# A change to a kernel

A Trainium2 kernel in raw Bass. Each change is traced through the code before it is run; then its result is given, and at the end why.

## The inputs

From the reference program:

~~~python
D_MODEL = 1024
BATCH = 1
SEQ = 256
DEPTH = 1
HEAD_DIM = 64
DIL_GROUPS = ((128, 1), (512, 4), (2048, 16))
N_DIL_GROUPS = 3
A_HEADS_PER_GROUP = 4
A_HEADS = N_DIL_GROUPS * A_HEADS_PER_GROUP
A_WIDTH = A_HEADS * HEAD_DIM
A_OUT = A_HEADS_PER_GROUP * HEAD_DIM
SB_HEADS = 8
SB_WIDTH = SB_HEADS * HEAD_DIM
BLOCK = 128
ROPE_THETA = 10000.0
MEM_LEN = 256
X_HEADS = 4
X_HEAD_DIM = 128
X_WIDTH = X_HEADS * X_HEAD_DIM
D_FF = ((8 * D_MODEL // 3 + 127) // 128) * 128
CONV_WIDTH = 3
EPS = 1e-6
IN_COLS = 3 * A_WIDTH + 3 * SB_WIDTH + 2 * D_MODEL
DEPTH_2 = 2
CHUNK = 64
D_POOL = D_MODEL // 4
POOL_WINDOWS = (2, 4, 8, 16)
N_POOL_GROUPS = len(POOL_WINDOWS)
POOL_GROUP = D_POOL // N_POOL_GROUPS
D_GMLP = 3 * D_MODEL // 8
GMLP_HEADS = 4
GMLP_HEAD_DIM = D_GMLP // GMLP_HEADS
GMLP_BLOCK = 128
D_CONV = D_MODEL - D_POOL - D_GMLP
CONV_WIDTH_2 = 31
D_MIX = D_POOL + D_GMLP + D_CONV
D_IN = D_POOL + 2 * D_GMLP + 2 * D_CONV
D_FF_2 = 2816
N_EXPERTS = 8
TOP_K = 2
def setup_inputs(seed=0):
    out = dict(first_inputs(seed))
    for name, value in second_inputs(seed + 1).items():
        if name != "x":
            out[name + "_2"] = value
    return out
def setup_inputs(seed=0):
    import zlib
    import numpy as np
    out = dict(_drawn_inputs(seed))
    spreads = {}
    factors = {'b_gate': 8.0,
     'ln_x_g': 4.219,
     'ln_mem_g': 7.967,
     'ln_ffn_g': 6.452,
     'conv_b': 8.0,
     'gm_norm_g_2': 3.542,
     'conv_ln_b_2': 3.648,
     'conv_pw_b_2': 2.989}
    for name, (base, spread) in spreads.items():
        noise = np.random.default_rng([zlib.crc32(name.encode()), seed]).standard_normal(out[name].shape)
        drawn = base * np.exp(spread * noise) if base else spread * noise
        out[name] = __import__('jax').numpy.asarray(drawn.astype(out[name].dtype))
    for name, factor in factors.items():
        out[name] = (out[name] * factor).astype(out[name].dtype)
    return out
~~~

## The kernel

This version passes the check below. Parts that the changes do not touch are left out, as marked.

~~~python
from contextlib import ExitStack
import numpy as np
import concourse.bass as bass
from concourse import mybir
F = mybir.dt.float32
FR = mybir.dt.float32r
I32 = mybir.dt.int32
ALU = mybir.AluOpType
ACT = mybir.ActivationFunctionType
AX = mybir.AxisListType.X
CAP = 128
NEG = -1.0e30
EPS = 1e-6
# ... lines 14 to 20 stand in the diff
    PCOL[_name] = _n
    _n += _k
NPRM = _n
# ... lines 24 to 26 left out
CCOL = {}
# ... lines 28 to 32 left out
def shape_constants(cap):
# ... lines 34 to 49 left out
        for b, (tb, sb) in enumerate(((0, 0), (1, 0), (1, 1))):
# ... lines 51 to 57 left out
    band = np.zeros((128, 4, 384))
# ... lines 59 to 66 left out
    c["iota"] = np.tile(np.where(p < cap, p, -5000)[None, :], (128, 1))
# ... lines 68 to 70 left out
    c["eidx"] = np.tile(e[None, :] * 1.0, (128, 1))
    return np.concatenate([np.asarray(c[n], np.float32).reshape(128, k) for n, k in CONSTS], axis=1)
class Queue:
    def __init__(self, sem):
        self.sem, self.n, self.items, self.seen = sem, 0, [], {}
    def wait(self, *waits):
# ... lines 77 to 85 left out
    def op(self, fn, *waits, inc=True):
        self.wait(*waits)
# ... lines 88 to 105 left out
class Count:
    def __init__(self, sem):
        self.sem, self.n = sem, 0
# ... lines 109 to 112 left out
    def __init__(self, banks):
        self.aps, self.free, self.order, self.at = banks, [[] for _ in banks], list(range(len(banks))), 0
    def use(self, order):
        self.order, self.at = list(order), 0
    def take(self):
        b = self.order[self.at % len(self.order)]
        self.at += 1
        return b
def program(nc, x, mem, consts, w, out, cap):
    ctx = ExitStack()
    with ctx:
        def sem(name):
            return ctx.enter_context(nc.semaphore(name))
        def at(name, shape, off, dt=F):
            n = int(np.prod(shape[1:])) * 4
            assert off + n <= nc.sbuf_usable_end, (name, off, n)
            return nc.alloc_sbuf_tensor_at(name, shape, dt, offset=off)
        arena = nc.sbuf_bytes_remaining() if callable(nc.sbuf_bytes_remaining) else nc.sbuf_bytes_remaining
        base = nc.sbuf_usable_end - arena
        base += -base % 32
        KB = 1024
# ... lines 134 to 138 left out
        X = at("X", [128, 2, 1024], b0)
        RAH = at("RAH", [128, 2048], b0 + 8 * KB, FR)
        RAL = at("RAL", [128, 2048], b0 + 16 * KB, FR)
        RBH = at("RBH", [128, 2048], b0 + 24 * KB, FR)
        RBL = at("RBL", [128, 2048], b0 + 32 * KB, FR)
        b0 += 40 * KB
        cb = at("cb", [128, 256], b0)
        prm = at("prm", [128, 512], b0 + KB)
        sm = at("sm", [128, 256], b0 + 3 * KB)
        ph = b0 + 4 * KB
        ident, ones = cb[:, 0:128], cb[:, 128:256]
        banks = [ctx.enter_context(nc.psum_tensor(f"bank{i}", [128, 512], F)) for i in range(8)]
        ps = Banks(banks)
        pe, act, dve, pool, sp = (Queue(sem(n)) for n in ("s_pe", "s_act", "s_dve", "s_pool", "s_sp"))
        engines = [pe, act, dve, pool]
        def fence():
            toks = [q.now() for q in engines]
            for q in engines:
                q.wait(*[t for t in toks if t[1]])
# ... lines 158 to 160 left out
        def load(dst, src, *waits, eng=None):
# ... lines 162 to 166 left out
            q.wait(before if before[1] else None, *waits)
            q.items.append(lambda e: e.dma_start(dst, src).then_inc(c.sem, 16))
# ... lines 169 to 172 left out
        def add(key, ap, k0, kc, n0, n):
            plan.append((key, rows(ap, k0, kc, n0, n), kc, n))
# ... lines 175 to 243 left out
        class Weights:
            def __init__(self):
                self.slots = [(r, Count(sem(f"s_raw{i}")), []) for i, r in enumerate(raw)]
# ... lines 247 to 256 left out
            def grow(self, tensors, fenced):
                for i, r in enumerate(tensors):
                    self.slots.append((r, Count(sem(f"s_rawx{len(self.slots)}")), list(fenced)))
# ... lines 260 to 304 left out
            def release(self, n, tok):
                self.released[n] = [tok]
            def ahead(self, depth=2):
                while self.split <= min(self.taken + depth, self.limit - 1):
                    self.do_split()
        sp.dma_inc = {}
        def pcol(name, i):
            c = PCOL[name] + i
            return prm[:, c:c + 1]
# ... lines 314 to 319 left out
                def f(e):
                    for q, (a, b) in enumerate(kcs):
                        last = product(e, q, a, b)
                    return last
# ... lines 324 to 342 left out
        nAH, nAL, nBH, nBL = k8(RAH), k8(RAL), k8(RBH), k8(RBL)
# ... lines 344 to 352 left out
        norm_r = []
# ... lines 354 to 381 left out
        def stat(q, slot, tb):
            return sm[:, 32 * q + slot + tb:32 * q + slot + tb + 1]
# ... lines 384 to 410 left out
                def f(e, b=b, k=k):
                    for tb in range(2):
                        last = e.transpose(banks[b][:, tb * 128:tb * 128 + 128],
                                           scr[:, tb, k * 128:(k + 1) * 128], ident)
                    return last
# ... lines 416 to 421 left out
        def norm_T(src, scr, gname, g0, H, L, slot, *waits):
            ts = norm_rows(src, scr, slot, *waits)
            got = norm_cols(scr, ts, gname, g0, H, L, *waits)
            W.ahead(1)
            return got
# ... lines 427 to 429 left out
        M = at("M", [128, 2, 1024], ph + 60 * KB)
        junkM = at("junkM", [128, 2, 1024], base + 48 * KB + 40 * KB + 24 * KB)
        scr = at("scr", [128, 2, 1024], ph)
# ... lines 433 to 448 left out
        loads = param_loads(PARAMS[:2], 0, act)
        W = Weights()
# ... lines 451 to 459 left out
        def cload(t, first, last, eng=None):
            c0, c1_ = CCOL[first][0], sum(CCOL[last])
            return [load(t[:, 0:c1_ - c0], consts[:, c0:c1_], eng=eng)]
        c1 = at("c1", [128, 128 + 128 + 256 + 256 + 1152 + 384], ph + 50 * KB)
# ... lines 464 to 470 left out
        ts = norm_rows(X, scr, 0, lx, late=first_params)
        nx, tn = norm_cols(scr, ts, "ln_mix_g", 0, nAH, nAL, tprm)
        def other_params():
            b = ps.take()
            def f(e):
                for i in range(4):
                    last = e.transpose(banks[b][:, i * 128:(i + 1) * 128], stage[:, i, :], ident)
                return last
# ... lines 479 to 484 left out
        qB = at("qB", [128, 4, 256], ph + 18 * KB)
# ... lines 486 to 491 left out
        yTH = at("yTH", [128, 6, 256], ph + 60 * KB, FR)
        yTL = at("yTL", [128, 6, 256], ph + 66 * KB, FR)
        all8 = [(k, k) for k in range(8)]
        def evac(dst, src, *waits, eng=act):
            if eng is act:
                return act.op(lambda e: e.activation(dst, src, ACT.Copy), *waits)
            return dve.op(lambda e: e.tensor_copy(dst, src), *waits)
# ... lines 499 to 548 left out
        def put(dstf, toks):
            def g(tb, src, t):
                toks.append(evac(dstf(tb), src, t))
                return toks[-1]
            return g
        for _ in v_proj("va", 512, put(lambda tb: vA[:, tb, 0:512], va_t), nAH, nAL, nx):
            pass
        rope_finish()
        Wt = W.take("va2")
        for tb in range(2):
# ... lines 559 to 592 left out
        def attn_a():
# ... lines 594 to 596 left out
            for i in range(len(its) + 2):
                if i < len(its):
                    j, tb = its[i]
                    W_ = 128 * (tb + 1)
                    S = SC[i % 2]
# ... lines 602 to 721 left out
                        def f(e, b=b, l=l, n=n):
                            e.matmul(banks[b][:, 0:384], suf, l[:, n:n + 384], start=True, stop=False)
                            return e.matmul(banks[b][:, 128:256], ones, l[:, n + 256:n + 384], start=False,
                                            stop=True)
# ... lines 726 to 770 left out
        n1 = {}
        mixH, mixL = nBH, nBL
# ... lines 773 to 776 left out
        Wt = W.take("bra")
# ... lines 778 to 784 left out
        for s in range(4):
# ... lines 786 to 802 left out
            tm_ = dve.op(lambda e, pr=pr: e.tensor_tensor(pr[0], pr[0], pr[1], ALU.add), d)
            h, l = mixH[:, 2 * s:2 * s + 2, :], mixL[:, 2 * s:2 * s + 2, :]
            v = pr[0].rearrange("p (m n) -> p m n", m=2)
            ta = act.op(lambda e, h=h, v=v: e.activation(h, v, ACT.Copy), tm_, mixf)
# ... lines 807 to 809 left out
        def down_banks():
            ps.use(range(4, 8))
        def down(Wt, nH, nL, kcs, start, stop, *waits, by=None, acc=(0, 1, 2, 3)):
            got = []
            for i, b in enumerate(acc):
                half = i % 2
                got.append(tstat(Wt, banks[b][:, :], nH, nL, i // 2, kcs, (512 * half, 512 * half + 512),
                                 start, stop, ps.free[b] if start else None, *waits, by=by))
            return got
        def add_down(t, acc=(0, 1, 2, 3)):
            done = ([], [])
            for i, b in enumerate(acc):
                half = i % 2
                xs = X[:, i // 2, 512 * half:512 * half + 512]
                done[i // 2].append(dve.op(lambda e, xs=xs, b=b: e.tensor_tensor(xs, xs, banks[b][:, :],
# ... lines 825 to 848 stand in the diff
        mixd = [mixed[2], mixed[3]]
        for i in range(4 + 2):
            if i < 4:
                b = ps.take()
                def f(e, b=b, i=i):
                    for tb in range(2):
                        last = e.matmul(banks[b][:, 256 * tb:256 * tb + 256], qB[:, i, tb * 128:tb * 128 + 128],
                                        kX[:, i, :], start=True, stop=True)
                    return last
                t = pe.op(f, q_t[i], xk_t[i], ps.free[b])
                S = SC[i % 2]
# ... lines 860 to 865 left out
                ta = [act.op(lambda e, b=b, S=S, tb=tb, mx=mx, zz=zz: e.activation(
# ... lines 867 to 887 left out
            if i >= 2:
                q = i - 2
                b = ps.take()
                def f(e, b=b, q=q):
                    for mb in range(2):
                        last = e.matmul(banks[b][:, 0:256], vX[:, mb, q * 128:(q + 1) * 128],
                                        PT[q % 2][:, 256 * mb:256 * mb + 256], start=(mb == 0), stop=(mb == 1))
                    return last
                t = pe.op(f, st[("e", q)], xv_t, ps.free[b])
                st[("v", q)] = t
                g = split_from_psum(yTH[:, q, :], yTL[:, q, :], banks[b][:, 0:256], t)
                ps.free[b] = g
# ... lines 900 to 911 stand in the diff
        yg = at("yg", [128, 2, 384], ph + 18 * KB)
        gmrow = at("gmrow", [128, 384], ph + 21 * KB)
        wsr = at("wsr", [128, 4, 128], ph + 23 * KB)
        wsT = at("wsT", [128, 4, 128], ph + 25 * KB)
        pww = at("pww", [128, 3, 384], ph + 27 * KB)
        plw = at("plw", [128, 2, 64], ph + 32 * KB)
        band = at("band", [128, 4, 384], ph + 50 * KB)
        hc = at("hc", [128, 3, 288], ph + 35 * KB)
# ... lines 920 to 923 left out
        sgc = at("sgc", [128, 3, 256], ph + 56 * KB)
        py = at("py", [128, 2, 256], ph + 59 * KB)
        at_rows = at("at_rows", [128, 2, 256], ph + 61 * KB)
        diag = at("diag", [128, 31, 128], base + 112 * KB)
        rt = at("rt", [128, 8, 8], ph + 72 * KB)
        rtH = at("rtH", [128, 8, 8], ph + 72 * KB + 256, FR)
        rtL = at("rtL", [128, 8, 8], ph + 72 * KB + 512, FR)
        c2 = at("c2", [128, 328], ph + 73 * KB)
        def row_load(dst, vec, n, *waits):
            return load(dst, vec.rearrange("(a n) -> a n", a=1).broadcast_to([128, n]), *waits)
        def layer_loads(l, *waits):
            a = [row_load(gmrow[:, :], w["gm_norm_g_2"][l], 384, *waits),
                 load(wsr[:, :, :], w["gm_ws_2"][l].rearrange("h i j -> i h j"), *waits),
                 load(pww[:, :, :], w["conv_pw_w_2"][l].rearrange("(c p) n -> p c n", p=128), *waits)]
            for q in range(2):
# ... lines 939 to 993 stand in the diff
                            ev[1] = dve.op(lambda e, G=G, V=V, Y=Y: e.tensor_tensor(
                                Y[:, :, :], G[:, :, :], V[:, :, :], ALU.mult), last, ev[0], gfree[i % 2])
# ... lines 996 to 998 left out
                    ta = act.op(lambda e, h=h, yf=yf: e.activation(h, yf, ACT.Copy), ev[1], hfree[i % 4])
                    tl = dve.op(lambda e, h=h, l=l, yf=yf: e.tensor_tensor(l, yf, h.bitcast(F), ALU.subtract), ta)
                    gfree[i % 2] = [ta, tl]
                    hT[i] = ([ta, tl], h.rearrange("p (m t) -> p m t", m=2), l.rearrange("p (m t) -> p m t", m=2))
# ... lines 1003 to 1031 stand in the diff
            def tap(u, k):
                return hc[:, u, 2 + k:258 + k], prm[:, dwc + u + 3 * k:dwc + u + 3 * k + 1]
            def taps():
# ... lines 1035 to 1045 left out
                        tc[u] = t[u]
                        yield
            dve_taps = taps()
# ... lines 1049 to 1089 stand in the diff
            cat = {}
            pooled = []
            for m in range(2):
# ... lines 1093 to 1107 left out
                def f(e, b=b, tb=tb):
                    for h in range(4):
                        last = e.matmul(banks[b][:, 96 * h:96 * h + 96], wsT[:, h, :],
                                        vn[:, tb, 96 * h:96 * h + 96], start=True, stop=True)
                    return last
# ... lines 1113 to 1121 left out
            def f(e, b=b):
                for k in range(31):
                    last = e.matmul(banks[b][:, 0:256], diag[:, k, :], hc[:, 0, 2 + k:258 + k],
                                    start=(k == 0), stop=(k == 30))
                return last
# ... lines 1127 to 1133 left out
                def f(e, b=b, m=m):
                    for q in range(2):
                        last = e.matmul(banks[b][64 * q:64 * q + 64, 0:256], plw[64 * q:64 * q + 64, m, :],
                                        py[64 * q:64 * q + 64, m, :], start=True, stop=True)
                    return last
# ... lines 1139 to 1156 left out
                def f(e):
                    for u in range(3):
                        last = e.matmul(banks[b][:, 0:256], ones, src[:, u, :], start=(u == 0), stop=(u == 2))
                    return last
# ... lines 1161 to 1193 left out
            def f(e, b=b):
                for tb in range(2):
                    last = e.matmul(banks[b][:, 128 * tb:128 * tb + 128], ones, rs[:, tb, 0:128],
                                    start=True, stop=True)
                return last
            t = pe.op(f, t, ps.free[b])
            rstd = banks[b][:, 0:256]
            ts = []
            for u in range(3):
                t1 = dve.op(lambda e, u=u: e.tensor_tensor(dd[:, u, :], dd[:, u, :], rstd, ALU.mult), t)
                ts.append(act.op(lambda e, u=u: e.activation(sq[:, u, :], dd[:, u, :], ACT.Silu,
                                                             bias=pcol("conv_ln_b_2", 3 * l + u),
                                                             scale=pcol("conv_ln_g_2", 3 * l + u)), t1))
# ... lines 1207 to 1211 left out
            for u in range(3):
# ... lines 1213 to 1226 left out
                cat[5 + u] = [ta_, tl]
            if l == 1:
# ... lines 1229 to 1287 stand in the diff
        Pm = [at(f"Pm{i}", [128, 2, 128], ph + 18 * KB + KB * i, FR) for i in range(2)]
        Pt = [at(f"Pt{i}", [128, 256], ph + 20 * KB + KB * i, FR) for i in range(2)]
        hTH = [at(f"hTH{i}", [128, 512], ph + 22 * KB + 4 * KB * i, FR) for i in range(2)]
        hTL = [at(f"hTL{i}", [128, 512], ph + 24 * KB + 4 * KB * i, FR) for i in range(2)]
        yH = at("yH", [128, 1024], ph + 30 * KB, FR)
        yL = at("yL", [128, 1024], ph + 34 * KB, FR)
        sg = [at(f"sg{i}", [128, 512], ph + 38 * KB + 4 * KB * i) for i in range(2)]
# ... lines 1295 to 1301 stand in the diff
        def f(e, b=b):
            for k in range(8):
                last = mm3(e, banks[b][0:8, 0:256], rtH[:, k, :], rtL[:, k, :], nBH[:, k, :], nBL[:, k, :],
                           k == 0, k == 7)
            return last
# ... lines 1307 to 1310 left out
        ps.free[b] = [t]
        trow = scale_rows(scr, None, tx, lg, tn)
        b = ps.take()
        def f(e, b=b):
            for tb in range(2):
                last = e.transpose(banks[b][:, 8 * tb:8 * tb + 8], lgT[0:8, 128 * tb:128 * tb + 128],
                                   ident[0:8, 0:8])
            return last
# ... lines 1319 to 1322 left out
        L = rr[:, 0:16].rearrange("p (t e) -> p t e", t=2)
        gate = rr[:, 16:32].rearrange("p (t e) -> p t e", t=2)
        sel = rr[:, 32:48].rearrange("p (t e) -> p t e", t=2)
        pos = rr[:, 48:64].rearrange("p (t e) -> p t e", t=2)
        num = rr[:, 64:72]
        A4 = rr[:, 128:256].rearrange("p (t e j) -> p t e j", t=2, e=8)
# ... lines 1329 to 1336 stand in the diff
        t1 = dve.op(lambda e: e.tensor_tensor(A4, lj, le, ALU.is_gt), t)
        t2 = dve.op(lambda e: e.tensor_tensor(B4, lj, le, ALU.is_equal), t)
# ... lines 1339 to 1350 left out
        tp = pe.op(f, tsel, lc2, ps.free[b])
# ... lines 1352 to 1364 left out
        ps.free[b] = [t]
# ... lines 1366 to 1376 left out
        misc.free = ps.free
        misc.use([2, 3])
        def experts(jobs, posof, gateof, ready0):
            chunks = [(j, i) for j in range(jobs) for i in range(7)]
            st = {}
            gfree = {}
# ... lines 1383 to 1392 left out
                def f(e):
                    for tb in range(2):
                        last = e.transpose(banks[b][:, 128 * tb:128 * tb + 128], p[:, tb, :].bitcast(F), ident)
                    return last
# ... lines 1397 to 1523 left out
        tx = experts(8, lambda j, tb: pos[:, tb, j:j + 1], lambda j, tb: gate[:, tb, j:j + 1], [tpos, tgate])
# ... lines 1525 to 1531 left out
        W.limit = len(plan)
# ... lines 1533 to 1557 left out
        sp.wait(tjobs)
# ... lines 1559 to 1566 left out
        def branch(q, inner, n0, n1, dmas):
            def f(e):
# ... lines 1569 to 1573 left out
                with e.Else():
                    if n1 > n0:
                        e.wait_ge(q.sem, n0)
                        e.sem_inc(q.sem, n1 - n0)
# ... lines 1578 to 1587 left out
        junk = at("junk", [128, 2, 1024], ph + 22 * KB)
        t = scale_rows(X, 6, tx, tx2, lgf, junk=junk)
        s_out = Count(sem("s_out"))
        for tb in range(2):
# ... lines 1592 to 1636 left out
~~~

## The check

Each version is built for the chip and then run in the instruction-level simulator with its race detector on. The run must end, and the outputs must be finite and agree with the reference within bounds. A version can fail by a data race, a semaphore race, a deadlock, NaN or inf, wrong values, a read of memory that it has not written, or a refusal by the build. The simulator fills memory that was never written with NaN and refuses most reads of bytes that still belong to an earlier tile. The race detector takes semaphore waits and drains, with what follows from them, as order. Queue order serves between TensorE's matmuls and transposes, except in the row-tile case below; on another engine it does not order a compute instruction's write after an earlier compute instruction's read, whatever the distance. It also counts as data races, when nothing orders them, two engines on one PSUM bank and 32-partition quadrant, reads included; two matmuls from different row tiles of one tiling mode into one bank and quadrant; and two Pool instructions in which different Q7 cores both read or both write the same 16 partitions, the cores being counted from each operand's start partition. A wait on an engine's compute instruction covers its earlier compute instructions. Most reads of SBUF or PSUM bytes last written under another tensor's name are refused, padding included.

## Change 1, to the kernel above

~~~diff
--- before.py
+++ after.py
@@ -14,7 +14,7 @@
 PARAMS = [("ln_mix_g", 8), ("ln_mem_g", 8), ("ln_x_g", 8), ("ln_ffn_g", 8), ("b_gate", 16),
           ("conv_b", 44), ("conv_w", 132), ("norm1_g_2", 16), ("norm2_g_2", 16), ("pool_scale_2", 4),
           ("conv_dw_w_2", 186), ("conv_dw_b_2", 6), ("conv_ln_g_2", 6), ("conv_ln_b_2", 6),
-          ("conv_pw_b_2", 6), ("gm_b_2", 8)]
+          ("conv_pw_b_2", 6), ("gm_b_2", 8), ("ln_f_g", 8)]
 PCOL = {}
 _n = 0
 for _name, _k in PARAMS:
@@ -825,24 +825,133 @@
                                                                                  ALU.add), t[i]))
                 ps.free[b] = [done[i // 2][-1]]
             return done
+        class Rows:
+            def __init__(self, slot):
+                self.slot, self.last = slot, {}
+            def added(self, i, t):
+                tb, h = i // 2, i % 2
+                self.last[i] = act.op(lambda e: e.activation(
+                    scr[:, tb, 512 * h:512 * h + 512], X[:, tb, 512 * h:512 * h + 512], ACT.Square,
+                    accum_out=stat(3 + h, self.slot, tb)), t)
+            def half_sums(self, slot, last, eps):
+                t = []
+                for tb in range(2):
+                    c0, c1, d = (stat(q, slot, tb) for q in (3, 4, 5))
+                    t.append(dve.op(lambda e, c0=c0: e.tensor_scalar(c0, c0, -0.5 / 1024, -0.5 * eps, ALU.mult,
+                                                                     ALU.add), last[2 * tb]))
+                for tb in range(2):
+                    c0, c1, d = (stat(q, slot, tb) for q in (3, 4, 5))
+                    t[tb] = dve.op(lambda e, c0=c0, c1=c1, d=d: e.scalar_tensor_tensor(
+                        d, c1, -0.5 / 1024, c0, ALU.mult, ALU.add), t[tb], last[2 * tb + 1])
+                return t
+            def finish(self, tpe):
+                t = newton([[stat(q, self.slot, tb) for q in (0, 5, 6)] for tb in range(2)],
+                           self.half_sums(self.slot, self.last, EPS))
+                return sm[:, self.slot:self.slot + 2], t
+        class Lazy:
+            def __init__(self, gcol, H, L, rows, home):
+                self.gcol, self.H, self.L, self.rows = gcol, H, L, rows
+                self.R = at(f"R{len(norm_r)}", [128, 256], home)
+                self.D = at(f"D{len(norm_r)}", [128, 2, 128], home + KB)
+                norm_r.append(None)
+                self.n = [None] * 8
+            def turn(self, k, b):
+                def f(e):
+                    for tb in range(2):
+                        last = e.transpose(banks[b][:, tb * 128:tb * 128 + 128],
+                                           X[:, tb, k * 128:(k + 1) * 128], ident)
+                    return last
+                self.tp = pe.op(f, self.tx[0][k // 4], self.tx[1][k // 4], ps.free[b])
+                return self.tp
+            def split(self, k, b, t):
+                self.n[k] = split_from_psum(self.H[:, k, :], self.L[:, k, :], banks[b][:, 0:256], t,
+                                            scale=self.gcol(k))
+                ps.free[b] = self.n[k]
+            def last_slab(self, Wt, nH, nL, kcs, *waits, by=None, acc=(0, 1, 2, 3), spare=(4, 5, 6, 7)):
+                self.tx = ([None, None], [None, None])
+                self.acc, self.spare = acc, spare
+                def bank(i):
+                    h = i % 2
+                    return tstat(Wt, banks[acc[i]][:, :], nH, nL, i // 2, kcs, (512 * h, 512 * h + 512),
+                                 False, True, *waits, by=by)
+                def add(i, t):
+                    xs = X[:, i // 2, 512 * (i % 2):512 * (i % 2) + 512]
+                    d = dve.op(lambda e: e.tensor_tensor(xs, xs, banks[acc[i]][:, :], ALU.add), t)
+                    ps.free[acc[i]] = [d]
+                    self.tx[i // 2][i % 2] = d
+                    return d
+                d0 = add(0, bank(0))
+                self.rows.added(0, d0)
+                d2 = add(2, bank(2))
+                d1 = add(1, bank(1))
+                t = [self.turn(k, spare[k]) for k in range(4)]
+                t3 = bank(3)
+                W.release(Wt[3], t3)
+                for k in range(4):
+                    self.split(k, spare[k], t[k])
+                d3 = add(3, t3)
+                self.rows.added(2, d2)
+                self.rows.added(1, d1)
+                self.rows.added(3, d3)
+            def later(self):
+                t = [self.turn(4 + k, b) for k, b in enumerate(self.spare)]
+                for k, b in enumerate(self.spare):
+                    self.split(4 + k, b, t[k])
+                self.r, self.tr = self.rows.finish(self.tp)
+                norm_r.append((self.r, self.tr))
+            def first_pair(self, Wt, bk):
+                nH, nL = self.H, self.L
+                for m in range(2):
+                    wstat(Wt, banks[bk[m]][:, 0:256], nH, nL, m, all8[:4], True, False, ps.free[bk[m]], by=self.n)
+                self.later()
+                tt = [wstat(Wt, banks[bk[m]][:, 0:256], nH, nL, m, all8[4:], False, True, by=self.n)
+                      for m in range(2)]
+                W.release(Wt[3], tt[1])
+                return tt
+            def spread(self):
+                R, D, r = self.R, self.D, self.r
+                td = [dve.op(lambda e, tb=tb: e.tensor_scalar(D[:, tb, :], ident, r[:, tb:tb + 1], None, ALU.mult),
+                             self.tr[tb]) for tb in range(2)]
+                b = ps.take()
+                def f(e):
+                    for tb in range(2):
+                        last = e.matmul(banks[b][:, 128 * tb:128 * tb + 128], ones, D[:, tb, :],
+                                        start=True, stop=True)
+                    return last
+                t = pe.op(f, td, ps.free[b])
+                self.tR = act.op(lambda e: e.activation(R[:, :], banks[b][:, 0:256], ACT.Copy), t)
+                ps.free[b] = [self.tR]
+            def second_pair(self, Wt, bk):
+                tt = [wstat(Wt, banks[bk[0]][:, 0:256], self.H, self.L, 0, all8, True, True, ps.free[bk[0]], by=self.n)]
+                self.spread()
+                tt.append(wstat(Wt, banks[bk[1]][:, 0:256], self.H, self.L, 1, all8, True, True, ps.free[bk[1]],
+                                by=self.n))
+                W.release(Wt[3], tt[1])
+                return tt
+            def scaled(self, dst, src, *waits):
+                return dve.op(lambda e: e.tensor_tensor(dst, src, self.R[:, :], ALU.mult), self.tR, *waits)
+        def gain(name, g0):
+            return lambda k: pcol(name, g0 + k)
         acc_wo = (4, 6, 5, 7)
+        lz = Lazy(gain("ln_x_g", 0), nAH, nAL, Rows(0), ph + 50 * KB)
         for s in range(4):
-            Wt = W.take("wo", 1 if s == 3 else 2)
-            t = down(Wt, mixH, mixL, [(0, 2 * s), (1, 2 * s + 1)], s == 0, s == 3, by=n1, acc=acc_wo)
-            W.release(Wt[3], t[3])
-        tx = add_down(t, acc_wo)
+            Wt = W.take("wo")
+            kcs = [(0, 2 * s), (1, 2 * s + 1)]
+            if s < 3:
+                t = down(Wt, mixH, mixL, kcs, s == 0, False, by=n1, acc=acc_wo)
+                W.release(Wt[3], t[3])
+            else:
+                lz.last_slab(Wt, mixH, mixL, kcs, by=n1, acc=acc_wo, spare=(0, 1, 2, 3))
+        ps.use([4, 5, 6, 7, 0, 1, 2, 3])
+        q_t = {}
+        tt = []
+        bk = [ps.take() for _ in range(4)]
+        tt += lz.first_pair(W.take("xq", 1), bk[0:2])
+        tt += lz.second_pair(W.take("xq", 1), bk[2:4])
+        for u in range(4):
+            q_t[u] = lz.scaled(qB[:, u, :], banks[bk[u]][:, 0:256], tt[u])
+            ps.free[bk[u]] = [q_t[u]]
         ps.use(range(8))
-        n2, tn = norm_T(X, scr, "ln_x_g", 0, nAH, nAL, 0, tx)
-        q_t = {}
-        for s in range(2):
-            Wt = W.take("xq")
-            for m in range(2):
-                u = 2 * s + m
-                b = ps.take()
-                t = wstat(Wt, banks[b][:, 0:256], nAH, nAL, m, all8, True, True, ps.free[b], by=n2)
-                q_t[u] = evac(qB[:, u, :], banks[b][:, 0:256], t)
-                ps.free[b] = [q_t[u]]
-            W.release(Wt[3], t)
         st = {}
         XS = 128.0 ** -0.5
         o_t = []
@@ -900,12 +1009,15 @@
                 o_t.append(g)
         down_banks()
         for s in range(2):
-            Wt = W.take("xo", 1 + (s < 1))
-            t = down(Wt, yTH, yTL, [(0, 2 * s), (1, 2 * s + 1)], s == 0, s == 1, by=o_t)
-            W.release(Wt[3], t[3])
-        tx = add_down(t)
-        ps.use(range(8))
-        n3, tn = norm_T(X, scr, "ln_ffn_g", 0, nAH, nAL, 0, tx)
+            Wt = W.take("xo")
+            kcs = [(0, 2 * s), (1, 2 * s + 1)]
+            if s < 1:
+                t = down(Wt, yTH, yTL, kcs, True, False, by=o_t)
+                W.release(Wt[3], t[3])
+            else:
+                lz = Lazy(gain("ln_ffn_g", 0), nAH, nAL, Rows(0), ph + 43 * KB)
+                lz.last_slab(Wt, yTH, yTL, kcs, by=o_t)
+        tx = lz.tx
         grow = at("grow", [128, 1024], ph + 8 * KB)
         vn = at("vn", [128, 2, 384], ph + 12 * KB)
         uu = at("uu", [128, 2, 384], ph + 15 * KB)
@@ -939,55 +1051,72 @@
                 a.append(load(plw[64 * q:64 * q + 64, :, :],
                               w["pool_w_2"][l].rearrange("(c q) i j -> q i c j", q=2)[q], *waits))
             return a
-        lg = row_load(grow[:, :], w["ln_f_g"], 1024, tx)
-        lcn = cload(band[:, :, :].rearrange("p g t -> p (g t)"), "band", "band")
         hz = pool.op(lambda e: e.memset(hc[:, :, 0:32], 0.0), tx)
-        ll = layer_loads(0, tx)
+        got = {}
+        def first_loads():
+            got["grow"] = row_load(grow[:, :], w["ln_f_g"], 1024, tx)
+            got["band"] = cload(band[:, :, :].rearrange("p g t -> p (g t)"), "band", "band")
+            got["layer"] = layer_loads(0, tx)
+        up = [[at(f"up{q}{m}", [128, 256], ph + (39 + 2 * q + m) * KB) for m in range(2)] for q in range(2)]
         fb = [at(f"fb{i}", [128, 2, 256], ph + 60 * KB + 2 * KB * i) for i in range(6)]
         CW = PCOL["conv_w"]
-        def ffn(ndy, conv):
-            down_banks()
+        def ffn(lz, conv, nxt, loads):
             hfree = {i: None for i in range(4)}
             gfree = {0: None, 1: None}
             hT = {}
             t = None
+            ps.use([0, 2, 1, 3, 4])
             for i in range(12):
+                if i == 1:
+                    down_banks()
+                if i == 2:
+                    loads()
                 if i < 11:
                     G, V, Y = fb[i % 2], fb[2 + i % 2], fb[4 + i % 2]
                     ev = {}
+                    early = []
+                    if i == 0:
+                        bk = [ps.take() for _ in range(4)]
+                        early.append((bk[0:2], lz.first_pair(W.take("ug", 1), bk[0:2])))
+                        early.append((bk[2:4], lz.second_pair(W.take("uv", 1), bk[2:4])))
                     for which, key in enumerate(("ug", "uv")):
-                        Wt = W.take(key)
-                        bk = [ps.take(), ps.take()]
-                        tt = [wstat(Wt, banks[bk[m]][:, 0:256], nAH, nAL, m, all8, True, True,
-                                    ps.free[bk[m]], by=ndy) for m in range(2)]
-                        W.release(Wt[3], tt[1])
+                        if i == 0:
+                            bk, tt = early[which]
+                        else:
+                            Wt = W.take(key)
+                            bk = [ps.take(), ps.take()]
+                            tt = [wstat(Wt, banks[bk[m]][:, 0:256], nAH, nAL, m, all8, True, True,
+                                        ps.free[bk[m]], by=lz.n) for m in range(2)]
+                            W.release(Wt[3], tt[1])
                         if not conv:
                             ev[which] = []
                             for m in range(2):
-                                src = banks[bk[m]][:, 0:256]
+                                src = up[which][m][:, :]
+                                tq = lz.scaled(src, banks[bk[m]][:, 0:256], tt[m], ev[0] if which else gfree[i % 2])
+                                ps.free[bk[m]] = [tq]
                                 if which == 0:
                                     tq = act.op(lambda e, G=G, m=m, src=src: e.activation(G[:, m, :], src, ACT.Silu),
-                                                tt[m], gfree[i % 2])
+                                                tq, gfree[i % 2])
                                 else:
                                     tq = dve.op(lambda e, G=G, Y=Y, m=m, src=src: e.tensor_tensor(Y[:, m, :], G[:, m, :], src, ALU.mult),
-                                                tt[m], ev[0], gfree[i % 2])
-                                ps.free[bk[m]] = [tq]
+                                                tq, ev[0], gfree[i % 2])
                                 ev[which].append(tq)
                             continue
                         D = (G, V)[which]
                         last = []
                         for m in range(2):
                             ch = 22 * which + 2 * i + m
-                            src = banks[bk[m]][:, 0:256]
+                            src = up[which][m][:, :]
+                            tq = lz.scaled(src, banks[bk[m]][:, 0:256], tt[m])
+                            ps.free[bk[m]] = [tq]
                             wc = [prm[:, CW + 44 * k + ch:CW + 44 * k + ch + 1] for k in range(3)]
                             ta = act.op(lambda e, D=D, m=m, src=src, wc=wc, ch=ch: e.activation(
                                 D[:, m, :], src, ACT.Identity, bias=pcol("conv_b", ch), scale=wc[2]),
-                                tt[m], gfree[i % 2])
+                                tq, gfree[i % 2])
                             tb_ = dve.op(lambda e, D=D, m=m, src=src, wc=wc: e.scalar_tensor_tensor(
                                 D[:, m, 1:256], src[:, 0:255], wc[1], D[:, m, 1:256], ALU.mult, ALU.add), ta)
                             last.append(dve.op(lambda e, D=D, m=m, src=src, wc=wc: e.scalar_tensor_tensor(
                                 D[:, m, 2:256], src[:, 0:254], wc[0], D[:, m, 2:256], ALU.mult, ALU.add), tb_))
-                            ps.free[bk[m]] = [last[-1]]
                         if which == 0:
                             ev[0] = act.op(lambda e, G=G: e.activation(G[:, :, :], G[:, :, :], ACT.Silu), last)
                         else:
@@ -1003,29 +1132,63 @@
                 if i > 0:
                     q = i - 1
                     rdy, h, l = hT[q]
-                    Wt = W.take("ud", 1 if i == 11 else 2)
-                    t = down(Wt, h, l, [(0, 0), (1, 1)], q == 0, q == 10, rdy)
-                    W.release(Wt[3], t[3])
-                    hfree[q % 4] = [t[3]]
-            return add_down(t)
-        tx = ffn(n3, True)
-        def mixers(l, ndy, ll, tx):
-            ps.use(range(4, 8))
+                    Wt = W.take("ud")
+                    if q == 10:
+                        nxt.last_slab(Wt, h, l, [(0, 0), (1, 1)], rdy)
+                    else:
+                        t = down(Wt, h, l, [(0, 0), (1, 1)], q == 0, False, rdy)
+                        W.release(Wt[3], t[3])
+                        hfree[q % 4] = [t[3]]
+            return nxt.tx
+        gg = sm[:, 240:248]
+        xg = at("xg", [128, 2, 1024], ph + 60 * KB)
+        junk2 = at("junk2", [128, 2, 1024], ph + 12 * KB)
+        class BothRows(Rows):
+            def gained(self, i):
+                tb, h = i // 2, i % 2
+                tg = dve.op(lambda e: e.tensor_tensor(xg[:, tb, 512 * h:512 * h + 512], X[:, tb, 512 * h:512 * h + 512],
+                                                      grow[:, 512 * h:512 * h + 512], ALU.mult), self.tx[i],
+                            got["grow"])
+                self.tg[i] = tg
+                self.last2[i] = act.op(lambda e: e.activation(
+                    junk2[:, tb, 512 * h:512 * h + 512], xg[:, tb, 512 * h:512 * h + 512], ACT.Square,
+                    accum_out=stat(3 + h, 2, tb)), tg)
+            def added(self, i, t):
+                Rows.added(self, i, t)
+                self.tx[i] = t
+            def finish(self, tpe):
+                for i in range(4):
+                    self.gained(i)
+                t1 = newton([[stat(q, 0, tb) for q in (0, 5, 6)] for tb in range(2)],
+                            self.half_sums(0, self.last, EPS))
+                t = self.half_sums(2, self.last2, 0.0)
+                t = [dve.op(lambda e, tb=tb: e.scalar_tensor_tensor(stat(5, 2, tb), stat(0, 0, tb), stat(0, 0, tb),
+                                                                    stat(5, 2, tb), ALU.mult, ALU.mult),
+                            t1[tb], t[tb]) for tb in range(2)]
+                t = [dve.op(lambda e, tb=tb: e.tensor_scalar(stat(5, 2, tb), stat(5, 2, tb), -0.5 * EPS, None,
+                                                             ALU.add), t[tb]) for tb in range(2)]
+                t = newton([[stat(q, 2, tb) for q in (0, 5, 6)] for tb in range(2)], t)
+                t = [dve.op(lambda e, tb=tb: e.tensor_tensor(stat(0, 2, tb), stat(0, 0, tb), stat(0, 2, tb),
+                                                             ALU.mult), t[tb]) for tb in range(2)]
+                self.x_out = tuple([act.op(lambda e, tb=tb: e.activation(
+                    X[:, tb, :], xg[:, tb, :], ACT.Copy, scale=stat(0, 0, tb)), t, tpe, *self.last.values())]
+                    for tb in range(2))
+                return sm[:, 2:4], t
+        both = BothRows(0)
+        both.tx, both.tg, both.last2 = {}, {}, {}
+        tgg = dve.op(lambda e: e.tensor_tensor(gg, prm[:, PCOL["ln_f_g"]:PCOL["ln_f_g"] + 8],
+                                               prm[:, PCOL["norm1_g_2"]:PCOL["norm1_g_2"] + 8], ALU.mult))
+        act.wait(tgg)
+        nxt = Lazy(lambda k: gg[:, k:k + 1], nAH, nAL, both, ph + 70 * KB)
+        tx = ffn(lz, True, nxt, first_loads)
+        lz, ll, lcn = nxt, got["layer"], got["band"]
+        def mixers(l, lz, ll, tx, nxt):
+            ndy = lz.n
+            ps.use([0, 2, 1, 3, 4])
             dwc = PCOL["conv_dw_w_2"] + 93 * l
             for k in range(31):
                 tdiag = pool.op(lambda e, k=k: e.tensor_scalar(
                     diag[:, k, :], ident, prm[:, dwc + 3 * k:dwc + 3 * k + 1], None, ALU.mult), tx)
-            b = ps.take()
-            def f(e, b=b):
-                for h in range(4):
-                    last = e.transpose(banks[b][:, h * 128:(h + 1) * 128], wsr[:, h, :], ident)
-                return last
-            t = pe.op(f, ll, ps.free[b])
-            bv = banks[b][:, :].rearrange("p (h i) -> p h i", h=4)
-            tw = [dve.op(lambda e, bv=bv: e.tensor_copy(wsT[0:64, :, :], bv[0:64, :, :]), t),
-                  dve.op(lambda e, bv=bv: e.tensor_copy(wsT[64:128, :, 64:128], bv[64:128, :, 64:128]), t),
-                  dve.op(lambda e: e.memset(wsT[64:128, :, 0:64], 0.0), t)]
-            ps.free[b] = [tw[1]]
             tg = {}
             th = {}
             tc = {}
@@ -1049,41 +1212,65 @@
             def some_taps(n):
                 for _ in range(n):
                     next(dve_taps, None)
-            for units in ((1, 2), (0,)):
-                for which in range(2):
-                    Wt = W.take("mc")
-                    for m, u in enumerate(units):
-                        b = ps.take()
-                        t = wstat(Wt, banks[b][:, 0:256], nAH, nAL, m, all8, True, True, ps.free[b], by=ndy)
-                        if which == 0:
-                            tg[u] = act.op(lambda e, u=u, b=b: e.activation(sgc[:, u, :], banks[b][:, 0:256],
-                                                                            ACT.Sigmoid), t)
-                            ps.free[b] = [tg[u]]
-                        else:
-                            th[u] = dve.op(lambda e, u=u, b=b: e.tensor_tensor(
-                                hc[:, u, 32:288], banks[b][:, 0:256], sgc[:, u, :], ALU.mult), t, tg[u], hz)
-                            ps.free[b] = [th[u]]
-                    W.release(Wt[3], t)
-                    if len(th) > 1:
-                        some_taps(4)
+            def gate_half(u, b, t):
+                t = lz.scaled(sgc[:, u, :], banks[b][:, 0:256], t)
+                ps.free[b] = [t]
+                t = act.op(lambda e: e.activation(sgc[:, u, :], sgc[:, u, :], ACT.Sigmoid), t)
+                tg[u] = lz.scaled(sgc[:, u, :], sgc[:, u, :], t)
+            def value_half(u, b, t):
+                th[u] = dve.op(lambda e: e.tensor_tensor(hc[:, u, 32:288], banks[b][:, 0:256], sgc[:, u, :],
+                                                         ALU.mult), t, tg[u], hz)
+                ps.free[b] = [th[u]]
+            bk = [ps.take() for _ in range(4)]
+            tt = lz.first_pair(W.take("mc", 1), bk[0:2]) + lz.second_pair(W.take("mc", 1), bk[2:4])
+            ps.use(range(4, 8))
+            for i, u in enumerate((1, 2)):
+                gate_half(u, bk[i], tt[i])
+            for i, u in enumerate((1, 2)):
+                value_half(u, bk[2 + i], tt[2 + i])
+            some_taps(4)
+            for half in (gate_half, value_half):
+                Wt = W.take("mc")
+                b = ps.take()
+                t = wstat(Wt, banks[b][:, 0:256], nAH, nAL, 0, all8, True, True, ps.free[b], by=ndy)
+                half(0, b, t)
+                W.release(Wt[3], t)
+                some_taps(4)
+            b = ps.take()
+            def f(e, b=b):
+                for h in range(4):
+                    last = e.transpose(banks[b][:, h * 128:(h + 1) * 128], wsr[:, h, :], ident)
+                return last
+            t = pe.op(f, ll, ps.free[b])
+            bv = banks[b][:, :].rearrange("p (h i) -> p h i", h=4)
+            tw = [dve.op(lambda e, bv=bv: e.tensor_copy(wsT[0:64, :, :], bv[0:64, :, :]), t),
+                  dve.op(lambda e, bv=bv: e.tensor_copy(wsT[64:128, :, 64:128], bv[64:128, :, 64:128]), t),
+                  dve.op(lambda e: e.memset(wsT[64:128, :, 0:64], 0.0), t)]
+            ps.free[b] = [tw[1]]
             act.op(lambda e: e.activation(sm[:, 250:251], sm[:, 251:252], ACT.Silu), tg[0], tzero)
+            def put_r(dstf, toks):
+                def g(tb, src, t):
+                    toks.append(act.op(lambda e: e.activation(dstf(tb), src, ACT.Copy, scale=lz.r[:, tb:tb + 1]),
+                                       t, lz.tr[tb]))
+                    return toks[-1]
+                return g
             tv = []
-            for _ in v_proj("mv", 384, put(lambda tb: vn[:, tb, :], tv), nAH, nAL, ndy):
+            for _ in v_proj("mv", 384, put_r(lambda tb: vn[:, tb, :], tv), nAH, nAL, ndy):
                 some_taps(5)
             r, tr = rstd_of(vn, yg, 384, 4, tv)
             tvn = [dve.op(lambda e, tb=tb: e.scalar_tensor_tensor(vn[:, tb, :], vn[:, tb, :], r[:, tb:tb + 1],
                                                                   gmrow[:, :], ALU.mult, ALU.mult), tr, ll)
                    for tb in range(2)]
             tu = []
-            for _ in v_proj("mu", 384, put(lambda tb: uu[:, tb, :], tu), nAH, nAL, ndy):
+            for _ in v_proj("mu", 384, put_r(lambda tb: uu[:, tb, :], tu), nAH, nAL, ndy):
                 some_taps(5)
             Wt = W.take("ma")
             ta = []
+            row = put_r(lambda tb: at_rows[:, tb, :], ta)
             for tb in range(2):
                 b = ps.take()
                 t = tstat(Wt, banks[b][:, 0:256], nAH, nAL, tb, all8, (0, 256), True, True, ps.free[b])
-                ta.append(evac(at_rows[:, tb, :], banks[b][:, 0:256], t))
-                ps.free[b] = [ta[tb]]
+                ps.free[b] = [row(tb, banks[b][:, 0:256], t)]
             W.release(Wt[3], t)
             some_taps(6)
             catH, catL = nBH, nBL
@@ -1229,59 +1416,31 @@
                 W.grow([at("rawx0", [128, 2048], ph + 46 * KB)], [q.now() for q in engines])
             down(Wt, catH, catL, [(1, 5)], False, False, by=cat)
             W.release(Wt[3], pe.now())
-            Wt = W.take("mo", 1)
-            t = down(Wt, catH, catL, [(0, 6), (1, 7)], False, True, by=cat)
-            W.release(Wt[3], t[3])
-            return add_down(t)
+            Wt = W.take("mo")
+            nxt.last_slab(Wt, catH, catL, [(0, 6), (1, 7)], by=cat)
+            return nxt.tx
         def scale_rows(dst, slot, *waits, junk=None):
             r, tr = rstd_of(X, scr if junk is None else junk, 1024, slot, *waits) if slot is not None else norm_r[-1]
             return [dve.op(lambda e, tb=tb: e.scalar_tensor_tensor(dst[:, tb, :], X[:, tb, :], r[:, tb:tb + 1],
                                                                    grow[:, :], ALU.mult, ALU.mult), tr[tb], *waits)
                     for tb in range(2)]
-        junk2, junk3 = (at(f"junk{q}", [128, 2, 1024], base + (80 + 8 * q) * KB) for q in (2, 3))
-        xg = at("xg", [128, 2, 1024], ph + 60 * KB)
-        tg = tuple([[dve.op(lambda e, tb=tb, h=h: e.tensor_tensor(
-            xg[:, tb, h:h + 512], X[:, tb, h:h + 512], grow[:, h:h + 512], ALU.mult), tx[tb][h // 512], lg)
-            for h in (0, 512)] for tb in range(2)])
-        sums = [square_sums(X, junk2, 1024, stat(3, 0, tb), stat(4, 0, tb), stat(5, 0, tb), EPS, tb, tx)[1]
-                for tb in range(2)]
-        sums2 = [square_sums(xg, junk3, 1024, stat(3, 2, tb), stat(4, 2, tb), stat(5, 2, tb), 0.0, tb, tg)[1]
-                 for tb in range(2)]
-        t1 = newton([[stat(q, 0, tb) for q in (0, 5, 6)] for tb in range(2)], [f() for f in sums])
-        t = [dve.op(lambda e, tb=tb: e.scalar_tensor_tensor(stat(5, 2, tb), stat(0, 0, tb), stat(0, 0, tb),
-                                                            stat(5, 2, tb), ALU.mult, ALU.mult),
-                    t1[tb], sums2[tb]()) for tb in range(2)]
-        t = [dve.op(lambda e, tb=tb: e.tensor_scalar(stat(5, 2, tb), stat(5, 2, tb), -0.5 * EPS, None, ALU.add),
-                    t[tb]) for tb in range(2)]
-        t = newton([[stat(q, 2, tb) for q in (0, 5, 6)] for tb in range(2)], t)
-        t = [dve.op(lambda e, tb=tb: e.tensor_tensor(stat(0, 2, tb), stat(0, 0, tb), stat(0, 2, tb), ALU.mult),
-                    t[tb]) for tb in range(2)]
-        x_out = ([act.op(lambda e: e.activation(X[:, 0, :], xg[:, 0, :], ACT.Copy, scale=stat(0, 0, 0)), t1, t)],
-                 [act.op(lambda e: e.activation(X[:, 1, :], xg[:, 1, :], ACT.Copy, scale=stat(0, 0, 1)), t1, t)])
-        ts = {}
-        for c in (0, 256, 512, 768):
-            got = [dve.op(lambda e, tb=tb, c=c: e.tensor_scalar(
-                scr[:, tb, c:c + 256], xg[:, tb, c:c + 256], stat(0, 2, tb), None, ALU.mult), t[tb])
-                for tb in range(2)]
-            ts[c // 128] = ts[c // 128 + 1] = got
-        tx = x_out
-        grow_free = list(tg)
-        ps.use(range(8))
-        n4, tn = norm_cols(scr, ts, "norm1_g_2", 0, nAH, nAL, t)
-        W.ahead(1)
-        tx = mixers(0, n4, ll, tx)
-        n5, tn = norm_T(X, scr, "norm2_g_2", 0, nAH, nAL, 0, tx)
-        ll = layer_loads(1, tx)
-        lg = row_load(grow[:, :], w["norm2_g_2"][1], 1024, grow_free)
-        lr = load(rt[:, :, :], w["moe_router_2"][0].rearrange("(c p) e -> p c e", p=128))
-        lc2 = cload(c2, "iota", "eidx")
-        tx = ffn(n5, False)
-        ps.use(range(8))
-        n6, tn = norm_T(X, scr, "norm1_g_2", 8, nAH, nAL, 0, tx)
+        nxt = Lazy(gain("norm2_g_2", 0), nAH, nAL, Rows(0), ph + 43 * KB)
+        mixers(0, lz, ll, tx, nxt)
+        lz, tx = nxt, nxt.tx
+        def second_loads():
+            got["layer"] = layer_loads(1, tx)
+            got["grow"] = row_load(grow[:, :], w["norm2_g_2"][1], 1024, list(both.tg.values()))
+            got["rt"] = load(rt[:, :, :], w["moe_router_2"][0].rearrange("(c p) e -> p c e", p=128))
+            got["c2"] = cload(c2, "iota", "eidx")
+        nxt = Lazy(gain("norm1_g_2", 8), nAH, nAL, Rows(0), ph + 70 * KB)
+        tx = ffn(lz, False, nxt, second_loads)
+        lz, ll, lg, lr, lc2 = nxt, got["layer"], got["grow"], got["rt"], got["c2"]
         t_rtH = act.op(lambda e: e.activation(rtH[:, :, :], rt[:, :, :], ACT.Copy), lr)
         t_rtL = dve.op(lambda e: e.tensor_tensor(rtL[:, :, :], rt[:, :, :], rtH[:, :, :].bitcast(F), ALU.subtract),
                     lr, t_rtH)
-        tx = mixers(1, n6, ll, tx)
+        nxt = Lazy(gain("norm2_g_2", 8), nBH, nBL, Rows(0), ph + 70 * KB)
+        tx = mixers(1, lz, ll, tx, nxt)
+        lz = nxt
         fenced = [q.now() for q in engines]
         rr = at("rr", [128, 512], ph + 15 * KB)
         flag = at("flag", [128, 8], ph + 17 * KB, I32)
@@ -1295,7 +1454,8 @@
         hh = [at(f"hh{i}", [128, 512], ph + 40 * KB + 4 * KB * i) for i in range(2)]
         iota, before, tie, eidx = c2[:, 0:128], c2[:, 128:256], c2[:, 256:320], c2[:, 320:328]
         ps.use(range(8))
-        n7, tn = norm_T(X, scr, "norm2_g_2", 8, nBH, nBL, 0, tx)
+        lz.later()
+        n7, tn = lz.n, [lz.tp]
         for q in engines:
             q.wait(fenced)
         b = ps.take()
@@ -1329,8 +1489,10 @@
         B4 = rr[:, 256:384].rearrange("p (t e j) -> p t e j", t=2, e=8)
         m1 = rr[:, 72:74]
         z1 = rr[:, 74:76]
-        t = dve.op(lambda e, b=b: e.tensor_copy(rr[:, 0:16], banks[b][:, 0:16]), t)
-        ps.free[b] = [t]
+        t = [dve.op(lambda e, b=b, tb=tb: e.tensor_scalar(rr[:, 8 * tb:8 * tb + 8], banks[b][:, 8 * tb:8 * tb + 8],
+                                                          lz.r[:, tb:tb + 1], None, ALU.mult), t, lz.tr[tb])
+             for tb in range(2)]
+        ps.free[b] = t
         lj = L.unsqueeze(2).broadcast_to([128, 2, 8, 8])
         le = L.unsqueeze(3).broadcast_to([128, 2, 8, 8])
         tie4 = tie.rearrange("p (e j) -> p e j", e=8)
~~~

### Trace

1. Hunks in order.
- `PARAMS` gains `("ln_f_g", 8)`, so `prm` has more columns.
- `Rows`/`Lazy` are added, with `R`, `D` at `home` and norm scales in `sm`. The "wo" tail and xq are rewritten: acc banks 4,6,5,7, spare 0-3, home ph+50 KB.
- The "xo" tail becomes `last_slab`, home ph+43 KB.
- Loads move into `first_loads`, and `up` tiles appear at ph+39..43 KB.
- `ffn` uses `lz.scaled`, and its first step uses banks 0,2,1,3,4.
- `BothRows`, `gg`, `xg` and `junk2` replace the double norm.
- `mixers`: gate/value halves, `put_r`, and a later `wsT` block.
- The tail uses nBH/nBL for layer 1, `second_loads`, and router logits scaled by `lz.r`.

2. Does `prm` overflow? The old sum is 32+16+44+132+16+16+4+186+6+6+6+6+8 = 478. The new one is 486, under 512, and under the four 128-column blocks that `other_params` transposes. `param_loads` is left out.

3. `last_slab`, matmul and transpose order. PE runs bank(0), bank(2), bank(1), four `turn`s, bank(3). `turn(k)` for k<4 reads X columns 0..511 and waits `self.tx[0][0]`, `self.tx[1][0]`, which are d0 and d2, both set earlier. `later` turns k=4..7 and waits d1, d3. Columns 512..1023 match. Transposes go to spare banks and wait `ps.free[b]`, so the open group in `acc[3]` keeps its written bits: a clear covers only the bank written.

4. Bank trips.
- xq: take order 4,5,6,7, and `spread` takes 0. Spare banks 0..3 are reused by `later`, whose turns wait on the splits in `ps.free`; bank 0 then waits split n[4].
- ffn i=0: bk=[0,2,1,3], spread takes 4, freed by n[4].
- i=1: `down_banks()` gives 4..7. The first `down` starts banks 0..3 and waits `ps.free[b]`, the `scaled` tokens.
- i=11 runs `last_slab` only, with spare 4..7 waiting their last `scaled`.
Each bank has one reader engine, or an act-then-dve pair through the split's tokens. The split body is left out.

5. Do splits overwrite an operand still being read? For ffn, H is nAH, and the last ug/uv products precede the turns on PE. For `mixers(1)`, H is nBH, the same memory as `catH`. bank(3) reads chunks 6 and 7, while `self.split(k...)` writes 0..3 only. Chunks 0..5 were read before the turns. Chunks 4..7 are written in `lz.later()`, after turns queued behind bank(3). That aliasing closes.

6. `first_pair` lists: `by=self.n` is the same list object that `later` fills before chunks 4..7 are used. Names `R{len(norm_r)}` stay unique, because each constructor and each `later` appends. `norm_r[-1]` in the MoE `scale_rows` is the pair from `lz.later()`.

7. `up` tiles, conv case. Old code freed the bank at `last[-1]`; now it is `[tq]`. The bank's only reader is now `scaled`, so that is right. Can iteration i+1's DVE write of `up[0][m]` pass the DVE read at i? ev[0] on act waits `last`, and ev[1] on dve waits ev[0]. For `up[1][m]`, ev[1] itself waits `last`, a DVE wait on its own semaphore. Both precede the next write.

8. Non-conv case: act reads `up[0][m]` for Silu, and the next scaled for "uv" waits `ev[0]`, which covers it. DVE reads `up[1][m]`, act `ta` waits ev[1], then DVE `tl` waits ta. The next write comes after `tl`, so order is established.

9. Spaces. `hc` ends at ph+38.4 KB, `up` covers 39..43, and R/D follow at 43..45. Home ph+70..72 meets `fb5`, and `rt` begins at 72. `spread` runs only in the following mixers, after all fb5 readers. `band` at 50..56 covers the first R/D; `row_load(... tx)` precedes it on the same issuing queue, and tx adds follow every `scaled` for qB. Whether other tiles in the omitted lines share 39..50 cannot be seen; each phase begins behind `tx` or PE tokens.

10. Does a wait vanish with `x_out`? It writes X on act, and formerly `tx = x_out`. Now `self.x_out` is never waited on. In mixers, DVE `add(0, ...)` reads and writes X. Between them: `finish` runs inside `later`, `spread` then issues `self.tR` on act, and every `scaled` on DVE waits `self.tR`. A wait on a compute instruction covers earlier compute instructions on that engine, so DVE is behind x_out.

11. act writes `at_rows` (61..63 KB), where act `x_out` read `xg` (60..68). Act queue order alone would not serve. The write waits PE t; PE had waited on bank frees from `scaled`, which waited tR, which covers x_out. The same kind of chain covers `vn` over `junk2`: `lz.tr` depends on `last2`.

12. Who writes `gg` before it is read? `tgg` on DVE, and `act.wait(tgg)` orders act. The split's low half on DVE follows act's high half if it waits on that, as every visible split does. `tgg` reads prm without a wait; the prm writers are far earlier, and DVE has since waited on much that consumed them. `sm` columns 240..247 clear stat(6, ...) at 192..201 and 250/251.

13. Arithmetic. `half_sums` gives d = -0.5/1024·(s0+s1) - 0.5·eps, with index 2tb and 2tb+1 matching `i // 2`. BothRows multiplies the second sum by r², subtracts 0.5·EPS, and returns r·r2. Transposed raw X times ln_f_g·norm1_g, then times R, is the double norm. `gate_half` yields sigmoid(Rg)·R; times the raw value it gives the right product. `put_r` scales rows by `lz.r`, and the router scales logits after the transpose by the per-token value.

14. `second_loads` runs inside ffn at i=2, before `tx = ffn(...)` assigns, so its tx is the mixer's; grow waits `both.tg`. The diag writes on pool wait tx, whose d3 follows the last PE read. `scaled`, reading PSUM and SBUF into SBUF, has one PSUM tensor input, which is legal.

15. Weights: `take("wo")` at s=3 now splits ahead by two, as s<3 did, with the previous tile released; `take(..., 1)` follows. Release of the ug tile is issued in first_pair before the second take. No cycle appears, though the split buffer count is left out.

16. Weighing: no printed line fails. The riskiest new access is the DVE add to X after the unwaited `x_out`, closed by `scaled` waiting `self.tR`. What remains is omitted text: `param_loads` with a one-dimensional `ln_f_g`, and tiles near ph+39..50. The forecast is a pass.

Verdict before the run: it passes the check (chance of passing: 75 in 100).

### Result

The version passed the check. It also gave the right result on a Trainium2 chip.

## Why change 1 passed

A near version failed with a data race:

~~~text
PsumBankConflict: PSUM bank conflict (core 0): DVE READ(bank0) and the earlier Activation READ(bank0) both use PSUM bank 0, partitions 0-31, and nothing orders them: the earlier instruction is Activation instruction #159 and engine DVE is only synchronized with Activation instructions through #158.
Prior Instruction I-2709 : ACT Activation out=[dt.float32r@RAH_61_set+256:[[2048, 128], [1, 256]]] in=[dt.float32@bank0_set+256:[[512, 128], [1, 256]], 0, dt.float32@prm_66_set+17:[[512, 128], [1, 1]], 0] func=ActivationFunctionType.Identity  update:S[s_act]++1
[cut]
~~~

From that version to this one (the hunks that bear on the fault; 4 others are left out):

~~~diff
--- before.py
+++ after.py
@@ -858,19 +858,17 @@
             def turn(self, k, b):
                 def f(e):
-                    for q in range(2):
-                        for tb in range(2):
-                            last = e.transpose(banks[b][:, 256 * q + tb * 128:256 * q + tb * 128 + 128],
-                                               X[:, tb, (k + q) * 128:(k + q + 1) * 128], ident)
+                    for tb in range(2):
+                        last = e.transpose(banks[b][:, tb * 128:tb * 128 + 128],
+                                           X[:, tb, k * 128:(k + 1) * 128], ident)
                     return last
                 self.tp = pe.op(f, self.tx[0][k // 4], self.tx[1][k // 4], ps.free[b])
                 return self.tp
             def split(self, k, b, t):
-                for q in range(2):
-                    self.n[k + q] = split_from_psum(self.H[:, k + q, :], self.L[:, k + q, :],
-                                                    banks[b][:, 256 * q:256 * q + 256], t, scale=self.gcol(k + q))
-                ps.free[b] = self.n[k] + self.n[k + 1]
-            def last_slab(self, Wt, nH, nL, kcs, *waits, by=None, acc=(0, 1, 2, 3), spare=(4, 5)):
+                self.n[k] = split_from_psum(self.H[:, k, :], self.L[:, k, :], banks[b][:, 0:256], t,
+                                            scale=self.gcol(k))
+                ps.free[b] = self.n[k]
+            def last_slab(self, Wt, nH, nL, kcs, *waits, by=None, acc=(0, 1, 2, 3), spare=(4, 5, 6, 7)):
                 self.tx = ([None, None], [None, None])
-                self.acc = acc
+                self.acc, self.spare = acc, spare
                 def bank(i):
                     h = i % 2
@@ -887,9 +885,9 @@
                 d2 = add(2, bank(2))
                 d1 = add(1, bank(1))
-                t = [self.turn(2 * q, spare[q]) for q in range(2)]
+                t = [self.turn(k, spare[k]) for k in range(4)]
                 t3 = bank(3)
                 W.release(Wt[3], t3)
-                for q in range(2):
-                    self.split(2 * q, spare[q], t[q])
+                for k in range(4):
+                    self.split(k, spare[k], t[k])
                 d3 = add(3, t3)
                 self.rows.added(2, d2)
@@ -943,6 +942,6 @@
                 W.release(Wt[3], t[3])
             else:
-                lz.last_slab(Wt, mixH, mixL, kcs, by=n1, acc=acc_wo, spare=(0, 1))
-        ps.use([2, 3, 6, 7, 0, 1, 4, 5])
+                lz.last_slab(Wt, mixH, mixL, kcs, by=n1, acc=acc_wo, spare=(0, 1, 2, 3))
+        ps.use([4, 5, 6, 7, 0, 1, 2, 3])
         q_t = {}
         tt = []
~~~

The tightest place is the split of transposed X. `split_from_psum` has ScalarE write the high half from the bank, and DVE then reads the same bank for the low half after waiting on that ScalarE instruction. This version keeps one chunk per bank: `banks[b][:, 0:256]`, with `self.turn(k, spare[k]) for k in range(4)` and `spare=(0, 1, 2, 3)`. No later ScalarE read of the bank is pending while DVE reads it, and `ps.free[b] = self.n[k]` holds back the next user.

The near version put two chunks in one bank. Its message shows ScalarE #159 reading `bank0_set+256` into `RAH_61_set+256` with scale column 17, which is `ln_x_g` (16) plus 1: chunk 1. DVE was synchronized only through #158, likely chunk 0's high half, so the DVE read is likely chunk 0's low half. The columns are disjoint, but the bank and partitions are the same.

The deciding rule is that two engines may not access one PSUM bank and 32-partition quadrant unordered, two reads included. The check and the message state it, and the Trainium skill's PSUM page gives it as a measured hardware error with wrong read data. The near version on a chip: not run. The body of `split_from_psum` is left out; the message supports the pairing.

The trace in hindsight. Step 4 decided it: it found "one reader engine, or an act-then-dve pair through the split's tokens" for each bank, which is exactly the property the near version lacked. It never asked what two chunks in one bank would do, and step 16 named the X add after `x_out` as riskiest instead. The column sums 478 and 486 recount correctly. Steps 4 and 12 rest on the left-out split body, step 9 on unseen tiles and the default issuing queue, step 15 on the left-out `take`. The pass settles for the simulator the doubts about `param_loads` and tiles near ph+39..50; the correct chip run shows no harm there.

To carry over. When a change packs PSUM chunks that ScalarE and then DVE each read, check that the next chunk's ScalarE read does not share a bank and quadrant unordered with the previous chunk's DVE read, even at disjoint columns; one chunk per bank avoids it here.
